# A change to a kernel

A Trainium2 kernel in raw Bass. Each change is traced through the code before it is run; then its result is given, and at the end why.

## The reference

~~~python
import jax, jax.numpy as jnp
from jax import lax
import numpy as np
D_MODEL = 1024
BATCH = 1
SEQ = 256
DEPTH = 2
N_MEM = 256
POOL_WINDOWS = (2, 4, 8, 16)
N_POOL_GROUPS = 4
POOL_WIDTH = D_MODEL // 2
POOL_GROUP = POOL_WIDTH // N_POOL_GROUPS
CONV_WIDTH = D_MODEL // 2
CONV_K = 3
N_XHEADS = 4
XHEAD_DIM = D_MODEL // N_XHEADS
D_FF = 2816
N_EXPERTS = 8
TOP_K = 2
D_FF_EXPERT = 3584
EPS = 1e-6
N_DENSE = (DEPTH + 1) // 2
N_MOE = DEPTH // 2
IN_WIDTH = POOL_WIDTH + 3 * CONV_WIDTH + 2 * D_MODEL
kernel_name = "hybrid_pool_shortconv_xattn_moe"
def rmsnorm(x, g):
    xf = x.astype(jnp.float32)
    y = xf * lax.rsqrt(jnp.mean(xf * xf, axis=-1, keepdims=True) + EPS)
    return (y * g.astype(jnp.float32)).astype(x.dtype)
def pool_mixer(u, w_group, scale):
    s = u.shape[1]
    uf = u.astype(jnp.float32)
    pos1 = jnp.arange(1, s + 1, dtype=jnp.float32)[None, :, None]
    outs = []
    for g, w in enumerate(POOL_WINDOWS):
        ug = uf[..., g * POOL_GROUP:(g + 1) * POOL_GROUP]
        cs = jnp.cumsum(ug, axis=1)
        lag = jnp.pad(cs, ((0, 0), (w, 0), (0, 0)))[:, :s]
        mean = (cs - lag) / jnp.minimum(pos1, float(w))
        outs.append(mean - ug)
    p = jnp.stack(outs, axis=2).astype(u.dtype)
    y = jnp.einsum('bsgc,gcd->bsgd', p, w_group)
    return y.reshape(u.shape) * scale
def short_conv(z, conv_w):
    s = z.shape[1]
    zp = jnp.pad(z, ((0, 0), (CONV_K - 1, 0), (0, 0)))
    y = conv_w[0] * zp[:, 0:s]
    for k in range(1, CONV_K):
        y = y + conv_w[k] * zp[:, k:k + s]
    return y
def cross_attention(h, mem_n, wq, wk, wv, wo):
    b, s, _ = h.shape
    m = mem_n.shape[1]
    q = (h @ wq).reshape(b, s, N_XHEADS, XHEAD_DIM)
    k = (mem_n @ wk).reshape(b, m, N_XHEADS, XHEAD_DIM)
    v = (mem_n @ wv).reshape(b, m, N_XHEADS, XHEAD_DIM)
    sc = jnp.einsum('bshd,bmhd->bhsm', q, k).astype(jnp.float32) * (XHEAD_DIM ** -0.5)
    p = jax.nn.softmax(sc, axis=-1).astype(v.dtype)
    o = jnp.einsum('bhsm,bmhd->bshd', p, v).reshape(b, s, D_MODEL)
    return o @ wo
def swiglu(h, wg, wu, wd):
    return (jax.nn.silu(h @ wg) * (h @ wu)) @ wd
def moe_ffn(h, w_router, wg, wu, wd):
    b, s, d = h.shape
    hf = h.reshape(b * s, d)
    logits = (hf @ w_router).astype(jnp.float32)
    topv, topi = lax.top_k(logits, TOP_K)
    wts = jax.nn.softmax(topv, axis=-1)
    gate = jnp.sum(jax.nn.one_hot(topi, N_EXPERTS, dtype=jnp.float32) * wts[..., None], axis=1)
    out = jnp.zeros_like(hf)
    for e in range(N_EXPERTS):
        out = out + gate[:, e:e + 1].astype(hf.dtype) * swiglu(hf, wg[e], wu[e], wd[e])
    return out.reshape(b, s, d)
def setup_inputs(seed: int = 0) -> dict:
    key = jax.random.key(seed)
    ks = jax.random.split(key, 32)
    f32 = jnp.float32
    def nrm(k, shape, fan_in):
        return jax.random.normal(k, shape, f32) * (fan_in ** -0.5)
    def gain(k, shape):
        return 1.0 + 0.05 * jax.random.normal(k, shape, f32)
    return {
        "x": jax.random.normal(ks[0], (BATCH, SEQ, D_MODEL), f32),
        "mem": jax.random.normal(ks[1], (BATCH, N_MEM, D_MODEL), f32),
        "g_mix": gain(ks[2], (DEPTH, D_MODEL)),
        "w_in": nrm(ks[3], (DEPTH, D_MODEL, IN_WIDTH), D_MODEL),
        "w_pool_group": nrm(ks[4], (DEPTH, N_POOL_GROUPS, POOL_GROUP, POOL_GROUP), POOL_GROUP),
        "pool_scale": gain(ks[5], (DEPTH, POOL_WIDTH)),
        "w_pool_out": nrm(ks[6], (DEPTH, POOL_WIDTH, D_MODEL), POOL_WIDTH),
        "conv_w": nrm(ks[7], (DEPTH, CONV_K, CONV_WIDTH), CONV_K),
        "w_conv_out": nrm(ks[8], (DEPTH, CONV_WIDTH, D_MODEL), CONV_WIDTH),
        "w_mix_out": nrm(ks[9], (DEPTH, D_MODEL, D_MODEL), D_MODEL),
        "g_xattn": gain(ks[10], (DEPTH, D_MODEL)),
        "g_mem": gain(ks[11], (DEPTH, D_MODEL)),
        "w_xq": nrm(ks[12], (DEPTH, D_MODEL, D_MODEL), D_MODEL),
        "w_xk": nrm(ks[13], (DEPTH, D_MODEL, D_MODEL), D_MODEL),
        "w_xv": nrm(ks[14], (DEPTH, D_MODEL, D_MODEL), D_MODEL),
        "w_xo": nrm(ks[15], (DEPTH, D_MODEL, D_MODEL), D_MODEL),
        "g_ffn": gain(ks[16], (DEPTH, D_MODEL)),
        "w_ff_gate": nrm(ks[17], (N_DENSE, D_MODEL, D_FF), D_MODEL),
        "w_ff_up": nrm(ks[18], (N_DENSE, D_MODEL, D_FF), D_MODEL),
        "w_ff_down": nrm(ks[19], (N_DENSE, D_FF, D_MODEL), D_FF),
        "w_router": nrm(ks[20], (N_MOE, D_MODEL, N_EXPERTS), D_MODEL),
        "w_e_gate": nrm(ks[21], (N_MOE, N_EXPERTS, D_MODEL, D_FF_EXPERT), D_MODEL),
        "w_e_up": nrm(ks[22], (N_MOE, N_EXPERTS, D_MODEL, D_FF_EXPERT), D_MODEL),
        "w_e_down": nrm(ks[23], (N_MOE, N_EXPERTS, D_FF_EXPERT, D_MODEL), D_FF_EXPERT),
        "g_final": gain(ks[24], (D_MODEL,)),
    }
def reference(x, mem, g_mix, w_in, w_pool_group, pool_scale, w_pool_out, conv_w, w_conv_out, w_mix_out,
              g_xattn, g_mem, w_xq, w_xk, w_xv, w_xo, g_ffn, w_ff_gate, w_ff_up, w_ff_down,
              w_router, w_e_gate, w_e_up, w_e_down, g_final):
    o_c = POOL_WIDTH
    o_b = o_c + CONV_WIDTH
    o_u = o_b + CONV_WIDTH
    o_g = o_u + CONV_WIDTH
    for l in range(DEPTH):
        h = rmsnorm(x, g_mix[l])
        z = h @ w_in[l]
        u_pool = z[..., :o_c]
        c_gate = z[..., o_c:o_b]
        b_gate = z[..., o_b:o_u]
        u_conv = z[..., o_u:o_g]
        gates = jax.nn.sigmoid(z[..., o_g:].astype(jnp.float32)).astype(x.dtype)
        y_pool = pool_mixer(u_pool, w_pool_group[l], pool_scale[l]) @ w_pool_out[l]
        y_conv = (b_gate * short_conv(c_gate * u_conv, conv_w[l])) @ w_conv_out[l]
        merged = gates[..., :D_MODEL] * y_pool + gates[..., D_MODEL:] * y_conv
        x = x + merged @ w_mix_out[l]
        h = rmsnorm(x, g_xattn[l])
        mem_n = rmsnorm(mem, g_mem[l])
        x = x + cross_attention(h, mem_n, w_xq[l], w_xk[l], w_xv[l], w_xo[l])
        h = rmsnorm(x, g_ffn[l])
        if l % 2 == 0:
            i = l // 2
            x = x + swiglu(h, w_ff_gate[i], w_ff_up[i], w_ff_down[i])
        else:
            i = l // 2
            x = x + moe_ffn(h, w_router[i], w_e_gate[i], w_e_up[i], w_e_down[i])
    return rmsnorm(x, g_final)
_drawn_inputs = setup_inputs
def setup_inputs(seed=0):
    import zlib
    import numpy as np
    out = dict(_drawn_inputs(seed))
    spreads = {}
    factors = {'g_xattn': 3.273, 'g_mem': 2.887}
    for name, (base, spread) in spreads.items():
        noise = np.random.default_rng([zlib.crc32(name.encode()), seed]).standard_normal(out[name].shape)
        drawn = base * np.exp(spread * noise) if base else spread * noise
        out[name] = __import__('jax').numpy.asarray(drawn.astype(out[name].dtype))
    for name, factor in factors.items():
        out[name] = (out[name] * factor).astype(out[name].dtype)
    return out
~~~

## The kernel

This version passes the check below. Parts that the changes do not touch are left out, as marked.

~~~python
import concourse.bass as bass
from concourse import mybir
F32 = mybir.dt.float32
F32R = mybir.dt.float32r
I32 = mybir.dt.int32
ALU = mybir.AluOpType
ACT = mybir.ActivationFunctionType
AX_X = mybir.AxisListType.X
P = 128
EPS = 1e-6
UNIT = 2048
RAW = 6
SPL = 3
SG = 3
CAP = 32 * SG
LOW = 32 * (SG - 1)
BIG = 3.0e38
HP = P // 2
QP = P // 4
FIRST = 7
# ... lines 21 to 24 left out
ROUNDS = 2
def trunk(nc, a, out):
    SEQ, D = a["x"].shape[1:]
    DEPTH = a["w_in"].shape[0]
    NT, KD = SEQ // P, D // P
    HALF = D // 2
    NG = HALF // P
    DFF = a["w_ff_gate"].shape[2]
    NE, DFE = a["w_e_gate"].shape[1], a["w_e_gate"].shape[3]
    NH = 4
    HD = D // NH
    C = 512
    WIDE = (512, 384)
    OVER = ROUNDS * NE
    COLS = NE - 1 + OVER + 1
    WINDOWS = (2, 4, 8, 16)
    PAD = max(WINDOWS)
    CK = a["conv_w"].shape[1]
    FH = DFF // 2
# ... lines 44 to 49 stand in the diff
        for k in range(0, kts, per):
            units.append((w, k, min(per, kts - k), col, cols))
    def add_square(w, chunks=(0, 1)):
# ... lines 53 to 79 left out
    U0 = len(units)
# ... lines 81 to 87 left out
    place_of = {}
    def place(name, shape, dt, where=None):
        size = 4
        for s in shape[1:]:
            size *= s
        if where is None:
            where = at["top"]
            at["top"] += (size + 63) // 64 * 64
        place_of[name] = where
        return nc.alloc_sbuf_tensor_at(name, shape, dt, offset=where)
# ... lines 98 to 102 left out
    kT = place("kT", [P, KD, SEQ], F32)
# ... lines 104 to 118 left out
    ring, ring_end = moe_top + 8192, at["top"]
    ident = place("ident", [P, P], F32)
# ... lines 121 to 127 left out
    rstd = place("rstd", [P, NORMS, NT], F32)
    mhalf = place("minus_half", [P, NT], F32)
    mx = place("max_s", [P, DEPTH, NH, NT], F32)
# ... lines 131 to 137 stand in the diff
    xm = place("mem_norm", [P, NT, D], F32, sc + 24576)
    rows = place("const_rows", [P, P], F32, sc + 8192)
    cg = place("c_gateT", [P, NG, SEQ], F32, sc)
    bg = place("b_gateT", [P, NG, SEQ], F32, sc + 4096)
    up = place("u_pool_pad", [P, NG, PAD + SEQ], F32, sc + 8192)
# ... lines 143 to 152 left out
    hg = place("h_tok", [P, NT, D], F32, place_of["kT"])
    m0 = moe_top
    def moe(name, shape, dt, region):
        t = place(name, shape, dt, region[0])
        n = 4
        for s in shape[1:]:
            n *= s
        region[0] += (n + 63) // 64 * 64
        assert region[0] <= region[1], name
        return t
    work = [m0, m0 + 6144]
    fixed = [m0 + 6144, m0 + 8192]
    small = [place_of["w_group"], place_of["w_group"] + 2048]
# ... lines 166 to 172 stand in the diff
    ones = moe("ones", [P, P], F32, fixed)
    wr2 = moe("w_rout_parts", [P, KD, 2 * NE], F32R, fixed)
    rev = moe("rev_index", [P, NT, NE], F32, small)
    rt = [moe(f"route{i}", [P, NT, NE], F32, small) for i in range(6)]
    rc = [moe(f"route_c{i}", [P, NT], F32, small) for i in range(9)]
    lgt = moe("logits", [P, NT, NE], F32, small)
    pos = moe("rank", [P, NT, NE], F32, small)
    gate = moe("gate", [P, NT, NE], F32, small)
    posv = moe("rank_of_visit", [P, NT, COLS], F32, small)
    gatev = moe("gate_of_visit", [P, NT, COLS], F32, small)
    above, within = [moe(f"rank_{n}", [P, NT, NE], F32, small) for n in ("above", "within")]
# ... lines 184 to 186 left out
    e_iota = moe("expert_iota", [P, NE], F32, tables)
    rank_of = moe("rank_of_visit_no", [P, NE], F32, tables)
    by_load = moe("rank_by_load", [P, NE], F32, tables)
    eid = moe("expert_of_visit", [P, NE], I32, tables)
    nvis = moe("last_visit", [P, 1], I32, tables)
    gc = moe("gate_slot", [P, 1], F32, tables)
    first_silu = moe("first_silu", [P, 1], F32, tables)
# ... lines 194 to 204 stand in the diff
    TURN = len(order)
    order += [("gate", 1, k) for k in range(4, KD)] + [("up", 1, k) for k in range(KD)]
    order += [("down", 0, k) for k in range(2, 8)] + [("down", 1, k) for k in range(4)]
    BODY = len(order)
    def first_of(w, g):
        return order.index((w, g, 0))
# ... lines 211 to 222 left out
    def covered(i):
        other = range(TURN, BODY) if i < TURN else range(TURN)
        return max(n for n in other if span[n][0] < span[i][1])
    names = """const_loaded mem_loaded mem_t1_loaded x_loaded wpg_loaded wrt_loaded gbc_loaded setup_done
        consts_done consts_used hi_ready lo_ready unit_used sumsq_ready rstd_ready xn_ready tp_done hi_evac
# ... lines 228 to 235 stand in the diff
        ctx.enter_context(nc.sbuf_tensor("arena", [P, arena_size // 4], F32))
        ps = ctx.enter_context(nc.psum_tensor("ps", [P, 8, 512], F32))
        s = {n: ctx.enter_context(nc.semaphore(n)) for n in names}
        raw_loaded = [ctx.enter_context(nc.semaphore(f"raw_loaded{i}")) for i in range(RAW)]
        moe_loaded = [ctx.enter_context(nc.semaphore(f"moe_loaded{i}")) for i in range(BODY)]
# ... lines 241 to 247 left out
        def bank(b):
            return ps[:, b, :]
# ... lines 250 to 254 left out
            return t[:, 0:nk * nn].rearrange("p (k n) -> p k n", k=nk)
        def cols(ap, c):
# ... lines 257 to 264 stand in the diff
        def groups_of(v):
            return SG - 1 if isinstance(v, int) and v in LIGHT else SG
        def landed(v):
            return every(v, 16, 16)
# ... lines 269 to 274 left out
        with nc.Block() as block:
            @block.sync
            def _(sp):
                def load_unit(u):
                    w, k, nk, col, nn = units[u]
                    if u >= RAW:
                        sp.wait_ge(s["lo_ready"], u - RAW + 1)
# ... lines 282 to 285 left out
                sp.dma_start(xm[:, 0, :], mem_rows[:, 0, :]).then_inc(s["mem_loaded"], 16)
                sp.dma_start(xm[:, 1:, :], mem_rows[:, 1:, :]).then_inc(s["mem_t1_loaded"], 16)
# ... lines 288 to 296 left out
                sp.dma_start(x[:], a["x"][0].rearrange("(t p) d -> p t d", p=P)).then_inc(s["x_loaded"], 16)
                load_unit(2)
# ... lines 299 to 304 stand in the diff
                        sp.dma_start(xm[:], mem_rows).then_inc(s["mem_loaded"], 16)
                        sp.wait_ge(s["group_done"], 1)
                        sp.dma_start(wpg[:], a["w_pool_group"][1].rearrange("g c d -> c g d")).then_inc(s["wpg_loaded"], 16)
                    load_unit(u)
                sp.wait_ge(s["merged_ready"], 2 * DEPTH)
                sp.dma_start(gbc[:], a["g_ffn"][1:2, :].broadcast_to([P, D])).then_inc(s["gbc_loaded"], 16)
                def load_expert_unit(i, e):
                    w, g, k = order[i]
                    if w == "down":
                        r, n = WIDE[g] // P, words(i) // D
                        q, part = divmod(k, r // n)
                        r0 = 4 * WIDE[0] * g + q * WIDE[g]
                        src = a["w_e_down"][0][bass.ds(e, 1), r0:r0 + WIDE[g], :].rearrange("e (p r) n -> p (e r) n", r=r)
                        src = src[:, part * n:(part + 1) * n, :]
                        dst = unit_t[i][:].rearrange("p (r n) -> p r n", n=D)
                    else:
                        c0 = 4 * WIDE[0] * g
                        src = a["w_e_" + w][0][bass.ds(e, 1), k * P:(k + 1) * P, c0:c0 + 4 * WIDE[g]].rearrange("e p n -> p e n")
                        dst = unit_t[i][:].rearrange("p (r n) -> p r n", r=1)
                    sp.dma_start(dst, src).then_inc(moe_loaded[i], 16)
# ... lines 325 to 333 stand in the diff
                        sp.wait_ge(s["unit_used"], mix_start[-1])
                    elif 3 <= block < 7:
                        sp.wait_ge(s["lo_ready"], U0 - RAW + block - 3 + 1)
                    elif block == 7:
                        sp.wait_ge(s["scores_done"], NH * DEPTH)
                    elif block == 8:
                        sp.wait_ge(s["o_done"], NH * DEPTH)
                    elif 12 <= block < 14:
                        sp.wait_ge(s["lo_ready"], U0 - 2 + block - 12 + 1)
                    elif 14 <= block < 20:
                        sp.wait_ge(s["unit_used"], U0 - SPL + (block - 14) // 2 + 1)
                    elif block == 20:
                        sp.wait_ge(s["unit_used"], U0)
                left = 0
                for i in range(TURN):
# ... lines 349 to 351 left out
                    load_expert_unit(i, FIRST)
                for i in range(TURN, BODY):
                    ring_wait(i, 0)
# ... lines 355 to 368 stand in the diff
            @block.gpsimd
            def _(pool):
                chain = [0]
                def link(ins):
                    chain[0] += 1
                    ins.then_inc(s["pool_chain"], 1)
                    pool.wait_ge(s["pool_chain"], chain[0])
                link(pool.memset(ident[:], 0.0))
                link(pool.affine_select(out=ident[:], in_=ident[:], compare_op=ALU.not_equal, fill=1.0, base=0,
                                        pattern=[[-1, P]], channel_multiplier=1))
                link(pool.memset(mhalf[:], -0.5))
                link(pool.iota(inv[:, :, :], pattern=[[0, NG], [1, PAD]], base=1, channel_multiplier=0,
# ... lines 381 to 386 stand in the diff
                    pool.wait_ge(s["sumsq_ready"], parts)
                    link(pool.tensor_tensor(sst[:, n, 0, :], ss[:, n, 0, :], ss[:, n, 1, :], ALU.add))
                    link(pool.tensor_scalar(sst[:, n, 1, :], sst[:, n, 0, :], 1.0 / D, EPS, ALU.mult, ALU.add))
                    pool.tensor_tensor(rstd[:, n, :], sst[:, n, 1, :], mhalf[:], ALU.pow).then_inc(s["rstd_ready"], 1)
                def pads(u_first):
                    pool.wait_ge(s["unit_used"], u_first + 1)
# ... lines 393 to 404 left out
                link(pool.iota(rev[:, :, :], pattern=[[0, NT], [-1, NE]], base=NE, channel_multiplier=0,
                               allow_small_or_imprecise_dtypes=True))
# ... lines 407 to 412 stand in the diff
                          allow_small_or_imprecise_dtypes=True)
                for v, r in enumerate(RANK_OF_VISIT):
                    link(pool.memset(rank_of[:, v:v + 1], float(r)))
                root(7, 32)
                def over_e(r):
                    return r.unsqueeze(1).to_broadcast([P, NE, NE])
                less, at_visit, prod = table
                count, key, cap, eidf, over, any_over, none_over = row
# ... lines 421 to 429 left out
                def total(dst, m):
                    link(pool.tensor_tensor(m[:, :, 0:4], m[:, :, 0:4], m[:, :, 4:8], ALU.add))
                    link(pool.tensor_tensor(m[:, :, 0:2], m[:, :, 0:2], m[:, :, 2:4], ALU.add))
                    link(pool.tensor_tensor(dst, m[:, :, 0], m[:, :, 1], ALU.add))
# ... lines 434 to 462 left out
                pool.wait_ge(s["s_ready"], 1)
# ... lines 464 to 466 left out
                for t in range(NT):
                    per_visit(posv[:, t, 0:NE], within[:, t, :])
                fill_columns(posv, float(CAP), above[:]).then_inc(s["table_ready"], 1)
                pool.wait_ge(s["gate_ready"], 1)
# ... lines 471 to 476 stand in the diff
                def copy(dst, src, scale=1.0):
                    return act.activation(dst, src, ACT.Copy, scale=scale)
                def split_to(u):
                    while p.u <= min(u, U0 - 1):
                        n = p.u
                        act.wait_ge(raw_loaded[n % RAW], 16 * (n // RAW + 1))
                        if n >= SPL:
                            act.wait_ge(s["unit_used"], n - SPL + 1)
                        size = units[n][2] * units[n][4]
                        copy(whi[n % SPL][:, 0:size], raw[n % RAW][:, 0:size]).then_inc(s["hi_ready"], 1)
# ... lines 487 to 504 left out
                def evac_norm(dst, row, lo=0, hi=KD // 2):
                    for kk in range(lo, hi):
                        act.wait_ge(s["tp_done"], p.q + 1)
                        src = bank(6 + p.q % 2).rearrange("p (k t) -> p k t", k=2)
# ... lines 509 to 548 left out
                for l in range(DEPTH):
# ... lines 550 to 659 left out
                    if l == 0:
# ... lines 661 to 667 left out
                        for f in range(2):
                            for i, (c0, n) in enumerate(FCH):
# ... lines 670 to 678 left out
                                copy(Fh[:, 4 * i:4 * i + nf, :], st2[i % 2][:, 0:nf, :]).then_inc(s["hi_evac"], 1)
# ... lines 680 to 689 left out
                        copy(cols(vv, 0), pair(p.c).rearrange("p (t n) -> p t n", t=NT)).then_inc(pair_free[p.c % 3], 1)
                        p.c += 1
                def gathered(v):
# ... lines 693 to 715 stand in the diff
                def act_t_copy(g, v, n_groups):
                    w = n_groups * WIDE[g]
                    act.wait_ge(s["t_done"], every(v, NG2, g + 1))
# ... lines 719 to 725 stand in the diff
                act.wait_ge(s["sel_ready"], 1)
                act.activation(rc[3][:], rc[2][:], ACT.Exp).then_inc(s["exp2_done"], 1)
                act.activation(first_silu[:], mhalf[:, 0:1], ACT.Silu)
                gathered(0)
                act.wait_ge(s["zero_done"], 1)
# ... lines 731 to 734 left out
                last = act.value_load(nvis[0:1, 0:1], min_val=NE - 1, max_val=NE - 1 + OVER)
# ... lines 736 to 740 left out
            def _(dve):
                p = At()
                chain = [0]
                def link(ins):
                    chain[0] += 1
                    ins.then_inc(s["dve_chain"], 1)
                    dve.wait_ge(s["dve_chain"], chain[0])
# ... lines 748 to 989 left out
                def first_max(src, top, hot, tmp, r):
                    link(dve.tensor_reduce(top[:], src, AX_X, ALU.max))
                    for t in range(NT):
                        last = dve.scalar_tensor_tensor(out=tmp[:, t, :], in0=src[:, t, :], scalar=top[:, t:t + 1],
# ... lines 994 to 996 left out
                    for t in range(NT):
                        last = dve.tensor_scalar(hot[:, t, :], rev[:, t, :], r[:, t:t + 1], None, ALU.is_equal)
                    link(last)
                first_max(lg, rc[0], rt[0], rt[1], rc[4])
                link(dve.scalar_tensor_tensor(out=rt[2][:], in0=rt[0][:], scalar=-BIG, in1=lg, op0=ALU.mult, op1=ALU.add))
                first_max(rt[2][:], rc[1], rt[3], rt[1], rc[5])
                dve.tensor_tensor(rt[4][:], rt[0][:], rt[3][:], ALU.add).then_inc(s["hot_ready"], 1)
# ... lines 1004 to 1036 stand in the diff
                    n = WIDE[g]
                    dve.wait_ge(s["unit_used"], every(v, BODY, U0 + end_of("up", g)))
                    dve.wait_ge(s["silu_ready"], every(v, NG2, g + 1))
# ... lines 1040 to 1068 stand in the diff
                link(dve.reciprocal(rc[5][:], rc[4][:]))
                link(dve.tensor_tensor(rc[6][:], rc[3][:], rc[5][:], ALU.mult))
                for t in range(NT):
                    last = dve.tensor_scalar(rt[5][:, t, :], rt[3][:, t, :], rc[6][:, t:t + 1], None, ALU.mult)
# ... lines 1073 to 1080 left out
                last = dve.value_load(nvis[0:1, 0:1], min_val=NE - 1, max_val=NE - 1 + OVER)
# ... lines 1082 to 1085 left out
            def _(pe):
# ... lines 1087 to 1093 left out
                def chunk_t(n_units, xs, ready, between=None):
                    take_pair()
                    o = tiles_of(p.c)
                    for j in range(n_units):
# ... lines 1098 to 1100 left out
                        for k in range(nk):
                            ready(k0 + k)
                            for d in range(nn // P):
                                for n, (wi, xi) in enumerate(PASSES):
                                    first = j == 0 and k == 0 and n == 0
                                    last = j == n_units - 1 and k == nk - 1 and n == 2
# ... lines 1107 to 1346 left out
                pe.matmul(bank(1)[:, 0:2 * NE], ones[:], both, start=True, stop=True).then_inc(s["count_done"], 1)
                def gather(n):
                    pe.wait_ge(s["s_ready"], n)
                    for k in range(KD):
                        o = bank(3 + k // 4)[:, (k % 4) * P:(k % 4 + 1) * P]
                        for t in range(NT):
                            ins = pe.matmul(o, hg[:, t, k * P:(k + 1) * P], S[:, t, :], start=t == 0, stop=t == NT - 1)
                        if k % 4 == 3:
                            ins.then_inc(s["g_done"], 1)
                def unit_landed(i, v):
                    pe.wait_ge(moe_loaded[i], landed(v))
                def gate_up(i, v, n_groups):
                    w_name, g, k = order[i]
                    n = WIDE[g]
                    b0 = 3 if w_name == "up" else 0
# ... lines 1362 to 1369 stand in the diff
                    if w_name == "gate" and g == 0 and k % 4 == 0:
                        pe.wait_ge(s[f"he{k // 4}_ready"], every(v, 1, 1))
# ... lines 1372 to 1376 left out
                    ins.then_inc(s["unit_used"], 1)
                def act_t_(g, v, n_groups):
                    pe.wait_ge(s["act_ready"], every(v, NG2, g + 1))
# ... lines 1380 to 1382 left out
                    ins.then_inc(s["t_done"], 1)
                def down(i, v, n_groups):
                    _, g, part = order[i]
# ... lines 1386 to 1391 stand in the diff
                    for k in range(n):
                        for h in range(n_groups):
                            lhs = aT[g][:, h * r + b0 + k, q0 * QP:(q0 + 1) * QP]
                            for q in range(4):
                                ins = pe.matmul(o[q * QP:(q + 1) * QP, h * 256:(h + 1) * 256], lhs,
                                                w[:, k, q * 256:(q + 1) * 256],
# ... lines 1398 to 1439 stand in the diff
                    visit(v)
                visit(last, groups_of(NE - 1), more=False)
        PIECES = [(c, t) for t in range(NT) for c in range(2)]
        with nc.Block() as block:
            @block.scalar
            def _(act):
                used = groups_of(NE - 1) * QP
# ... lines 1447 to 1449 left out
                ins.then_inc(s["tail_y32"], 1)
                for c, done in enumerate(("tail_y32", "tail_y32d")):
                    act.wait_ge(s[done], 1)
                    act.activation(yh[0:used, c * C:(c + 1) * C], y32[0:used, c * C:(c + 1) * C], ACT.Copy, scale=gc[0:used, 0:1]
                                   ).then_inc(s["tail_y"], 1)
                for n, (c, t) in enumerate(PIECES):
                    act.wait_ge(s["tail_x"], n + 1)
                    act.activation(xn[:, t, c * C:(c + 1) * C], x[:, t, c * C:(c + 1) * C], ACT.Square,
                                   accum_out=ss[:, 8, c, t:t + 1]).then_inc(s["tail_ss"], 1)
# ... lines 1459 to 1462 left out
            def _(dve):
                used = groups_of(NE - 1) * QP
# ... lines 1465 to 1473 left out
                for n, (c, t) in enumerate(PIECES):
                    dve.wait_ge(s["tail_sc"], n + 1)
                    xs = x[:, t, c * C:(c + 1) * C]
                    dve.tensor_tensor(xs, xs, bank(n), ALU.add).then_inc(s["tail_x"], 1)
# ... lines 1478 to 1526 left out
~~~

## The check

Each version is built for the chip and then run in the instruction-level simulator with its race detector on. The run must end, and the outputs must be finite and agree with the reference within bounds. A version can fail by a data race, a semaphore race, a deadlock, NaN or inf, wrong values, a read of memory that it has not written, or a refusal by the build. The simulator fills memory that was never written with NaN and refuses most reads of bytes that still belong to an earlier tile.

## Change 1, to the kernel above

~~~diff
--- before.py
+++ after.py
@@ -44,6 +44,10 @@
     FT = FH // P
     FCH = [(c, min(C, FH - c)) for c in range(0, FH, C)]
     assert NT == 2 and KD == 8 and NG == 4 and DEPTH == 2 and FH % P == 0 and DFE == 4 * sum(WIDE)
+    h_rows_dram = nc.dram_tensor("h_by_visit", [COLS * CAP, D], F32, kind="Internal").ap()
+    y_rows_dram = nc.dram_tensor("y_by_visit", [COLS * CAP, D], F32, kind="Internal").ap()
+    h_visit = h_rows_dram.rearrange("(v r) d -> v r d", r=CAP)
+    y_visit = y_rows_dram.rearrange("(v r) d -> v r d", r=CAP)
     units = []
     def add_units(w, kts, col, cols):
         per = UNIT // cols if cols == C else 4
@@ -131,7 +135,7 @@
     nmx = place("neg_max", [P, DEPTH, NH, NT], F32)
     sm = place("sum_s", [P, DEPTH, NH, NT], F32)
     rs = place("rsum_s", [P, DEPTH, NH, NT], F32)
-    place("act_tok1", [P, C], F32)
+    zeros = place("act_tok1", [P, C], F32)
     assert at["top"] <= nc.sbuf_usable_end, (at["top"], nc.sbuf_usable_end)
     arena_size = at["top"] - nc.sbuf_base
     xn = place("x_norm", [P, NT, D], F32, sc)
@@ -166,7 +170,8 @@
     tables = [place_of["act_tok1"], place_of["act_tok1"] + 2048]
     late = [place_of["a_hi"], place_of["a_hi"] + 8192]
     act_t = moe("act_tok", [P, SG * WIDE[0]], F32, work)
-    y32 = place("y_slots", [P, D], F32, m0)
+    hrow = place("h_slot_rows", [P, D], F32, place_of["kT"])
+    y32 = place("y_slots", [P, D], F32, place_of["kT"] + 4096)
     gbc = place("g_rows", [P, D], F32, m0)
     iota = moe("iota_slots", [P, P], F32, fixed)
     tri = moe("strict_upper", [P, P], F32, fixed)
@@ -194,11 +199,20 @@
     he = moe("h_slots", [P, KD, CAP], F32, late)
     S = moe("sel_tok", [P, NT, P], F32, late)
     ST = moe("sel_slot", [P, SEQ], F32R, late)
+    visit_no, visit_of, own_row, over_row = [moe(f"row_part{i}", [P, NE], F32, late) for i in range(4)]
+    row_in, row_over = [moe(f"row_of_pick{i}", [P, NT, NE], F32, late) for i in range(2)]
+    row_of = moe("row_of", [P, 2, NT], F32, late)
+    before_last = moe("before_last", [P, 2, NT], F32, late)
+    pick_gate = moe("gate_of_pick", [P, 2, NT], F32, late)
+    h_row = moe("h_row_index", [P, 2, NT], I32, late)
+    y_row = moe("y_row_index", [P, 2, NT], I32, late)
     yh = place("y_hi", [P, D], F32R, place_of["mem_hi"])
     yl = place("y_lo", [P, D], F32R, place_of["mem_hi"] + 4096)
     aT = [place("actT", [P, SG * WIDE[0] // P, P], F32, place_of["mem_lo"]),
           place("actT_end", [P, SG * WIDE[1] // P, P], F32, m0)]
     gfin = place("g_final_rows", [P, D], F32, ring)
+    picked = place("y_of_pick", [P, 2, NT, D], F32, ring + 6144)
+    PICKED_UNIT = 25
     order = []
     order += [("gate", 0, k) for k in range(KD)] + [("up", 0, k) for k in range(KD)]
     order += [("gate", 1, k) for k in range(4)] + [("down", 0, k) for k in range(2)]
@@ -228,8 +242,8 @@
         pads_ready pooled_ready group_done conv_ready yc_ready merged_f merged_ready scores_done max_ready
         exp_done probs_ready o_done o_ready ff_ready dve_chain pool_chain wrh_ready wrl_ready
         x_half count_done hg_ready logits_done hot_ready gatev_ready sel_ready rank_done exp2_done visits_ready count_ready eid_ready table_ready gate_ready
-        zero_done t_done g_done sc_done ts_done silu_ready he0_ready he1_ready yact_done ydve_done yhi_ready act_ready
-        actT_ready y_ready xadd_done st_ready s_ready tail_y32 tail_y32d tail_y tail_yl tail_sc tail_x tail_ss tail_r
+        zero_done h_zeroed h_stored h_loaded y_stored row_done picked_loaded pick_ready t_done g_done ts_done silu_ready he0_ready he1_ready yact_done ydve_done act_ready
+        actT_ready st_ready s_ready last_s_ready tail_y32 tail_y32d tail_y tail_yl tail_sc tail_x tail_ss tail_r
         tail_xg tail_o tail_o1 gfin_loaded stored""".split()
     import contextlib
     with contextlib.ExitStack() as ctx:
@@ -257,8 +271,8 @@
             return ap[:, :, c * C:(c + 1) * C]
         NG2 = len(WIDE)
         T_AFTER = (end_of("up", 0) + 1, end_of("up", 1) + 1)
-        SCATTER_AFTER, SCATTER_BANKS = 2, (3, 4, 6, 7)
-        ST_AFTER = first_of("up", 0) - 1
+        ST_AFTER = first_of("up", 1) - 1
+        Y_AFTER = TURN + 3
         GATHER_AFTER = BODY - 2
         def every(v, per, n):
             return v * per + n
@@ -299,6 +313,10 @@
                 load_unit(3)
                 sp.dma_start(wpg[:], a["w_pool_group"][0].rearrange("g c d -> c g d")).then_inc(s["wpg_loaded"], 16)
                 sp.dma_start(wrt[:], a["w_router"][0].rearrange("(k p) e -> p k e", p=P)).then_inc(s["wrt_loaded"], 16)
+                sp.wait_ge(s["setup_done"], 1)
+                for v in (NE - 1, COLS - 1):
+                    sp.dma_start(h_visit[v, 0:LOW, :].rearrange("r (c n) -> (r c) n", n=C), zeros[:]).then_inc(s["h_zeroed"], 16)
+                sp.dma_start(y_visit[COLS - 1, 0:LOW, :].rearrange("r (c n) -> (r c) n", n=C), zeros[:]).then_inc(s["y_stored"], 16)
                 for u in range(4, U0):
                     if u == q_start[0] + 4:
                         sp.wait_ge(s["merged_ready"], 2)
@@ -325,9 +343,24 @@
                 def ring_wait(i, v):
                     n = covered(i) - (BODY if i < TURN else 0)
                     sp.wait_ge(s["unit_used"], every(v, BODY, U0 + n + 1))
-                def load(e, v):
+                def load_rows(v, n_groups):
+                    sp.wait_ge(s["h_stored"], 16 * 2 * NT)
+                    n = n_groups * QP
+                    src = h_visit[bass.ds(v, 1), 0:n, :].rearrange("v r d -> r (v d)")
+                    sp.dma_start(hrow[0:n, :], src).then_inc(s["h_loaded"], 16)
+                def store_rows(v, n_groups):
+                    for done in ("yact_done", "ydve_done"):
+                        sp.wait_ge(s[done], every(v, 1, 0))
+                    n = n_groups * QP
+                    dst = y_visit[bass.ds(v - 1, 1), 0:n, :].rearrange("v r d -> r (v d)")
+                    sp.dma_start(dst, y32[0:n, :]).then_inc(s["y_stored"], 16)
+                def load(e, v, n_groups=SG, after_groups=SG):
                     for i in range(BODY):
                         ring_wait(i, v)
+                        if i == 0:
+                            load_rows(v, n_groups)
+                        elif i == Y_AFTER:
+                            store_rows(v, after_groups)
                         load_expert_unit(i, e)
                 def trunk_left(block):
                     if block == 1:
@@ -355,14 +388,15 @@
                     load_expert_unit(i, FIRST)
                 sp.wait_ge(s["eid_ready"], 1)
                 for v in range(1, NE - 1):
-                    load(sp.value_load(eid[0:1, v:v + 1], min_val=0, max_val=NE - 1), v)
+                    load(sp.value_load(eid[0:1, v:v + 1], min_val=0, max_val=NE - 1), v,
+                         groups_of(v), groups_of(v - 1))
                 sp.wait_ge(s["visits_ready"], 1)
                 last = sp.value_load(nvis[0:1, 0:1], min_val=NE - 1, max_val=NE - 1 + OVER)
                 with sp.If(last > NE - 1):
                     for r in range(ROUNDS):
                         with sp.Fori(0, NE) as e:
                             load(e, e + (NE - 1 + r * NE))
-                load(sp.value_load(eid[0:1, NE - 1:NE], min_val=0, max_val=NE - 1), last)
+                load(sp.value_load(eid[0:1, NE - 1:NE], min_val=0, max_val=NE - 1), last, groups_of(NE - 1))
                 sp.wait_ge(s["unit_used"], every(last, BODY, U0 + TURN + 1))
                 sp.dma_start(gfin[:], a["g_final"].rearrange("(a d) -> a d", a=1).broadcast_to([P, D])
                              ).then_inc(s["gfin_loaded"], 16)
@@ -381,6 +415,7 @@
                                allow_small_or_imprecise_dtypes=True))
                 for g, w in enumerate(WINDOWS):
                     link(pool.tensor_scalar(inv[:, g, :], inv[:, g, :], float(w), None, ALU.min))
+                link(pool.memset(zeros[:], 0.0))
                 pool.memset(rows[ROWS:, :], 0.0).then_inc(s["setup_done"], 1)
                 pool.wait_ge(s["setup_done"], 1)
                 def root(n, parts):
@@ -407,6 +442,8 @@
                 link(pool.memset(ones[:], 1.0))
                 link(pool.affine_select(out=tri[:], in_=ones[:], compare_op=ALU.is_gt, fill=0.0, base=0,
                                         pattern=[[1, P]], channel_multiplier=-1))
+                pool.wait_ge(s["h_zeroed"], 16 * 2)
+                pool.wait_ge(s["y_stored"], 16)
                 pool.memset(iota[:, CAP:], -float(NE * SEQ))
                 pool.memset(gc[:], 0.0).then_inc(s["setup_done"], 1)
                 pool.iota(e_iota[:, :], pattern=[[1, NE]], base=0, channel_multiplier=0,
@@ -471,6 +508,55 @@
                 for t in range(NT):
                     per_visit(gatev[:, t, 0:NE], gate[:, t, :])
                 fill_columns(gatev, 0.0, gate[:]).then_inc(s["gatev_ready"], 1)
+                pool.wait_ge(s["gatev_ready"], 1)
+                def over_t(r):
+                    return r[:].unsqueeze(1).to_broadcast([P, NT, NE])
+                link(pool.tensor_copy(visit_no[:], e_iota[:]))
+                link(pool.tensor_scalar(visit_no[:, NE - 1:NE], any_over[:, 0:1], float(OVER), float(NE - 1), ALU.mult, ALU.add))
+                link(pool.tensor_tensor(prod[:], at_visit[:].rearrange("p v e -> p e v"), over_e(visit_no[:]), ALU.mult))
+                total(visit_of[:], prod)
+                link(pool.tensor_scalar(own_row[:], visit_of[:], float(CAP), -1.0, ALU.mult, ALU.add))
+                link(pool.tensor_scalar(over_row[:], e_iota[:], float(CAP), float((NE - 1) * CAP - 1), ALU.mult, ALU.add))
+                link(pool.tensor_scalar(row_over[:], above[:], float(CAP), float((NE - 1) * CAP), ALU.is_gt, ALU.mult))
+                link(pool.tensor_tensor(row_over[:], row_over[:], above[:], ALU.add))
+                link(pool.tensor_tensor(row_over[:], row_over[:], over_t(over_row), ALU.add))
+                link(pool.tensor_tensor(row_in[:], pos[:], over_t(own_row), ALU.add))
+                link(pool.tensor_tensor(row_over[:], row_over[:], row_in[:], ALU.subtract))
+                link(pool.tensor_scalar(within[:], above[:], 0.0, None, ALU.is_gt))
+                link(pool.tensor_tensor(row_over[:], row_over[:], within[:], ALU.mult))
+                link(pool.tensor_tensor(row_in[:], row_in[:], row_over[:], ALU.add))
+                for c, hot in enumerate((rt[0], rt[3])):
+                    link(pool.tensor_tensor(row_over[:], row_in[:], hot[:], ALU.mult))
+                    for n in (4, 2):
+                        link(pool.tensor_tensor(row_over[:, :, 0:n], row_over[:, :, 0:n], row_over[:, :, n:2 * n], ALU.add))
+                    link(pool.tensor_tensor(row_of[:, c, :], row_over[:, :, 0], row_over[:, :, 1], ALU.add))
+                pool.tensor_copy(h_row[:], row_of[:]).then_inc(s["row_done"], 1)
+                pool.wait_ge(s["row_done"], 1)
+                for c in range(2):
+                    for t in range(NT):
+                        pool.indirect_dma_start(h_rows_dram[:, :], bass.IndirectOffsetOnAxis(ap=h_row[:, c, t:t + 1], axis=0),
+                                                hg[:, t, :], None).then_inc(s["h_stored"], 16)
+                link(pool.tensor_scalar(key[:, 0:1], visit_no[:, NE - 1:NE], float(CAP), None, ALU.mult))
+                flat_row = row_of[:].rearrange("p c t -> p (c t)")
+                link(pool.tensor_tensor(before_last[:].rearrange("p c t -> p (c t)"), flat_row,
+                                        key[:, 0:1].to_broadcast([P, 2 * NT]), ALU.subtract))
+                link(pool.tensor_scalar(before_last[:], before_last[:], 0.0, None, ALU.is_lt))
+                for c, g in enumerate((rc[5], rc[6])):
+                    link(pool.tensor_tensor(pick_gate[:, c, :], g[:], before_last[:, c, :], ALU.mult))
+                no_row = float((COLS - 1) * CAP)
+                link(pool.tensor_scalar(row_of[:], row_of[:], no_row, None, ALU.subtract))
+                link(pool.tensor_tensor(row_of[:], row_of[:], before_last[:], ALU.mult))
+                link(pool.tensor_scalar(row_of[:], row_of[:], no_row, None, ALU.add))
+                last = pool.value_load(nvis[0:1, 0:1], min_val=NE - 1, max_val=NE - 1 + OVER)
+                pool.wait_ge(s["unit_used"], every(last, BODY, U0 + PICKED_UNIT + 1))
+                pool.wait_ge(s["y_stored"], every(last, 16, 16))
+                pool.tensor_copy(y_row[:], row_of[:]).then_inc(s["row_done"], 1)
+                pool.wait_ge(s["row_done"], 2)
+                for c in range(2):
+                    for t in range(NT):
+                        pool.indirect_dma_start(picked[:, c, t, :], None, y_rows_dram[:, :],
+                                                bass.IndirectOffsetOnAxis(ap=y_row[:, c, t:t + 1], axis=0)
+                                                ).then_inc(s["picked_loaded"], 16)
             @block.scalar
             def _(act):
                 p = At()
@@ -693,23 +779,19 @@
                     act.wait_ge(s["g_done"], every(v, 2, 1))
                     copy(he[:, 0:4, :], bank(3).rearrange("p (k c) -> p k c", c=P)[:, :, 0:CAP]
                          ).then_inc(s["he0_ready"], 1)
-                def y_hi(v, n_groups):
-                    used = n_groups * QP
+                def y_out(v, n_groups):
                     act.wait_ge(s["unit_used"], every(v, BODY, U0))
+                    if not isinstance(v, int) or v > 1:
+                        act.wait_ge(s["y_stored"], every(v, 16, 0))
                     for q in range(2):
                         for g in range(n_groups):
                             ins = copy(y_rows(g, q), y_piece(g, q))
                     ins.then_inc(s["yact_done"], 1)
-                    for c, done in enumerate(("yact_done", "ydve_done")):
-                        act.wait_ge(s[done], every(v, 1, 1))
-                        copy(yh[0:used, c * C:(c + 1) * C], y32[0:used, c * C:(c + 1) * C], gc[0:used, 0:1]).then_inc(s["yhi_ready"], 1)
                 def silu(g, v, n_groups):
                     n = WIDE[g]
                     act.wait_ge(s["unit_used"], every(v, BODY, U0 + end_of("gate", g)))
                     if g:
                         act.wait_ge(s["t_done"], every(v, NG2, g))
-                    else:
-                        act.wait_ge(s["y_ready"], every(v, 2, 2))
                     act.activation(act_t[:, 0:n_groups * n].rearrange("p (h b c) -> p h b c", h=n_groups, c=P),
                                    ps[:, 0:n_groups, 0:n].rearrange("p h (c b) -> p h b c", c=P), ACT.Silu
                                    ).then_inc(s["silu_ready"], 1)
@@ -719,7 +801,8 @@
                     copy(aT[g][:].rearrange("p f c -> p (f c)")[:, 0:w],
                          ps[:, 3:6, :].rearrange("p a b -> p (a b)")[:, 0:w]).then_inc(s["actT_ready"], 1)
                 def visit(v, n_groups=SG, after_groups=SG):
-                    y_hi(v, after_groups)
+                    if not isinstance(v, int) or v:
+                        y_out(v, after_groups)
                     for g in range(NG2):
                         silu(g, v, n_groups)
                         act_t_copy(g, v, n_groups)
@@ -1004,33 +1087,24 @@
                 h_rows(1)
                 link(dve.tensor_tensor(rc[8][:], rc[1][:], rc[0][:], ALU.subtract))
                 dve.tensor_tensor(rc[2][:], rc[8][:], rstd[:, NORMS - 2, :], ALU.mult).then_inc(s["sel_ready"], 1)
-                def select(n, ranks):
+                def select(n, ranks, ready):
                     for t in range(NT):
                         ins = dve.tensor_scalar(S[:, t, :], iota[:], ranks[:, t, n], None, ALU.is_equal)
-                    ins.then_inc(s["s_ready"], 1)
+                    ins.then_inc(s[ready], 1)
                 def gathered(v):
                     dve.wait_ge(s["g_done"], every(v, 2, 2))
                     dve.tensor_copy(he[:, 4:, :], bank(4).rearrange("p (k c) -> p k c", c=P)[:, :, 0:CAP]
                                     ).then_inc(s["he1_ready"], 1)
-                def y_lo(v, n_groups):
-                    used = n_groups * QP
+                def y_out(v, n_groups):
                     dve.wait_ge(s["unit_used"], every(v, BODY, U0))
+                    if not isinstance(v, int) or v > 1:
+                        dve.wait_ge(s["y_stored"], every(v, 16, 0))
                     for q in range(2, 4):
                         for g in range(n_groups):
                             ins = dve.tensor_copy(y_rows(g, q), y_piece(g, q))
                     ins.then_inc(s["ydve_done"], 1)
-                    for c in range(2):
-                        cc = slice(c * C, (c + 1) * C)
-                        dve.wait_ge(s["yhi_ready"], every(v, 2, c + 1))
-                        dve.scalar_tensor_tensor(out=yl[0:used, cc], in0=y32[0:used, cc], scalar=gc[0:used, 0:1],
-                                                 in1=yh[0:used, cc].bitcast(F32), op0=ALU.mult, op1=ALU.subtract).then_inc(s["y_ready"], 1)
-                def add_piece(n, v):
-                    dve.wait_ge(s["sc_done"], every(v, 4, n + 1))
-                    t, c = n // 2, n % 2
-                    xs = x[:, t, c * C:(c + 1) * C]
-                    dve.tensor_tensor(xs, xs, bank(SCATTER_BANKS[n]), ALU.add).then_inc(s["xadd_done"], 1)
-                def slot_rows(v):
-                    dve.wait_ge(s["ts_done"], every(v, 1, 1))
+                def slot_rows():
+                    dve.wait_ge(s["ts_done"], 1)
                     dve.tensor_copy(ST[:], bank(5)[:, 0:SEQ])
                     dve.tensor_copy(gc[:], bank(5)[:, SEQ:SEQ + 1]).then_inc(s["st_ready"], 1)
                 def act_rows(g, v, n_groups):
@@ -1040,29 +1114,39 @@
                     rows_ = act_t[:, 0:n_groups * n].rearrange("p (h b c) -> p h b c", h=n_groups, c=P)
                     dve.tensor_tensor(rows_, rows_, ps[:, 3:3 + n_groups, 0:n].rearrange("p h (c b) -> p h b c", c=P),
                                       ALU.mult).then_inc(s["act_ready"], 1)
+                def add_picked():
+                    dve.wait_ge(s["row_done"], 2)
+                    dve.wait_ge(s["picked_loaded"], 16 * 2 * NT)
+                    for c in range(2):
+                        for t in range(NT):
+                            last_add = dve.scalar_tensor_tensor(out=x[:, t, :], in0=picked[:, c, t, :], scalar=pick_gate[:, c, t:t + 1],
+                                                                in1=x[:, t, :], op0=ALU.mult, op1=ALU.add)
+                        link(last_add)
                 def visit(v, n_groups=SG, after_groups=SG, more=True):
-                    y_lo(v, after_groups)
-                    for n in range(4):
-                        add_piece(n, v)
-                    slot_rows(v)
+                    if not isinstance(v, int) or v:
+                        y_out(v, after_groups)
+                    if not more:
+                        dve.wait_ge(s["table_ready"], 1)
+                        select(bass.ds(v, 1), posv, "last_s_ready")
                     act_rows(0, v, n_groups)
-                    if more:
-                        dve.wait_ge(s["table_ready"], 1)
-                        select(bass.ds(every(v, 1, 1), 1), posv)
+                    if not more:
+                        slot_rows()
                     act_rows(1, v, n_groups)
                     if more:
                         gathered(every(v, 1, 1))
+                    else:
+                        add_picked()
                 dve.wait_ge(s["rank_done"], 1)
                 rk = bank(0)[:, 0:NT * NE].rearrange("p (t e) -> p t e", t=NT)
                 link(dve.scalar_tensor_tensor(out=pos[:], in0=rk, scalar=1.0, in1=rt[4][:], op0=ALU.add,
                                               op1=ALU.mult))
-                select(slice(FIRST, FIRST + 1), pos)
+                select(slice(FIRST, FIRST + 1), pos, "s_ready")
                 dve.wait_ge(s["count_done"], 1)
                 dve.tensor_copy(rt[1][:], bank(1)[:, 0:NT * NE].rearrange("p (t e) -> p t e", t=NT)
                                 ).then_inc(s["count_ready"], 1)
                 for y in (yh, yl):
-                    dve.memset(y[CAP:, :].bitcast(F32), 0.0)
-                dve.memset(ps[:, 6:8, :], 0.0).then_inc(s["zero_done"], 1)
+                    ins = dve.memset(y[LOW:, :].bitcast(F32), 0.0)
+                ins.then_inc(s["zero_done"], 1)
                 gathered(0)
                 dve.wait_ge(s["exp2_done"], 1)
                 link(dve.tensor_scalar(rc[4][:], rc[3][:], 1.0, None, ALU.add))
@@ -1362,8 +1446,7 @@
                     if k == 0 and w_name == "gate" and g:
                         pe.wait_ge(s["silu_ready"], every(v, NG2, g))
                     elif k == 0 and w_name == "up" and g == 0:
-                        pe.wait_ge(s["xadd_done"], every(v, 4, 4))
-                        pe.wait_ge(s["st_ready"], every(v, 1, 1))
+                        pe.wait_ge(s["he1_ready"], every(v, 1, 1))
                     elif k == 0 and w_name == "up":
                         pe.wait_ge(s["actT_ready"], every(v, NG2, g))
                     unit_landed(i, v)
@@ -1386,6 +1469,9 @@
                     r, n = WIDE[g] // P, words(i) // D
                     q0, b0 = divmod(part * n, r)
                     pe.wait_ge(s["actT_ready"], every(v, NG2, g + 1))
+                    if g == 0 and part == 0:
+                        for done in ("yact_done", "ydve_done"):
+                            pe.wait_ge(s[done], every(v, 1, 0))
                     unit_landed(i, v)
                     w = unit_t[i][:].rearrange("p (r n) -> p r n", n=D)
                     o = ps[:, 6:8, :].rearrange("p a b -> p (a b)")
@@ -1398,42 +1484,42 @@
                                                 start=g == 0 and part == 0 and k == 0 and h % 2 == 0,
                                                 stop=i == BODY - 1 and k == n - 1, skip_group_check=True)
                     ins.then_inc(s["unit_used"], 1)
-                def scatter(v):
-                    pe.wait_ge(s["he1_ready"], every(v, 1, 1))
-                    pe.wait_ge(s["y_ready"], every(v, 2, 2))
-                    for n, b in enumerate(SCATTER_BANKS):
-                        t, c = n // 2, n % 2
-                        for m, y in enumerate((yh, yl)):
-                            ins = pe.matmul(bank(b), ST[:, t * P:(t + 1) * P], y[:, c * C:(c + 1) * C],
-                                            start=m == 0, stop=m == 1)
-                        ins.then_inc(s["sc_done"], 1)
                 def slot_t(v):
                     pe.wait_ge(s["gatev_ready"], 1)
+                    pe.wait_ge(s["last_s_ready"], 1)
                     for t in range(NT):
                         pe.transpose(bank(5)[:, t * P:(t + 1) * P], S[:, t, :], ident[:])
                     for t in range(NT):
                         ins = pe.matmul(bank(5)[:, SEQ:SEQ + 1], S[:, t, :],
-                                        gatev[:, t, bass.ds(every(v, 1, 0), 1)], start=t == 0, stop=t == NT - 1)
+                                        gatev[:, t, bass.ds(v, 1)], start=t == 0, stop=t == NT - 1)
                     ins.then_inc(s["ts_done"], 1)
+                def rows_t(v, n_groups):
+                    pe.wait_ge(s["h_loaded"], every(v, 16, 0))
+                    n = n_groups * QP
+                    for k in range(KD):
+                        o = bank(3 + k // 4)[:, (k % 4) * P:(k % 4) * P + n]
+                        ins = pe.transpose(o, hrow[0:n, k * P:(k + 1) * P], ident[0:n, 0:n])
+                        if k % 4 == 3:
+                            ins.then_inc(s["g_done"], 1)
                 keep_clock(4)
                 pe.wait_ge(s["hg_ready"], NT)
                 gather(1)
                 pe.wait_ge(s["zero_done"], 1)
                 pe.wait_ge(s["count_ready"], 1)
-                def visit(v, n_groups=SG, more=True):
+                def visit(v, n_groups=SG, next_groups=SG, more=True):
                     for i in range(BODY):
+                        if i == ST_AFTER + 1 and not more:
+                            pe.wait_ge(s["st_ready"], 1)
                         (down if order[i][0] == "down" else gate_up)(i, v, n_groups)
-                        if i == SCATTER_AFTER:
-                            scatter(v)
-                        if i == ST_AFTER:
+                        if i == ST_AFTER and not more:
                             slot_t(v)
                         for g in range(NG2):
                             if i == T_AFTER[g]:
                                 act_t_(g, v, n_groups)
                         if more and i == GATHER_AFTER:
-                            gather(every(v, 1, 2))
+                            rows_t(every(v, 1, 1), next_groups)
                 for v in range(STEADY):
-                    visit(v, groups_of(v))
+                    visit(v, groups_of(v), groups_of(v + 1))
                 pe.wait_ge(s["visits_ready"], 1)
                 last = pe.value_load(nvis[0:1, 0:1], min_val=NE - 1, max_val=NE - 1 + OVER)
                 with pe.Fori(STEADY, last) as v:
~~~

### Trace

1. Inventory, in diff order.
- Two Internal DRAM tensors, `h_rows_dram` and `y_rows_dram`, each of `COLS * CAP` rows. COLS = 7+16+1 = 24, CAP = 96, LOW = 64.
- `act_tok1` gains the name `zeros`. `hrow` is placed at `kT`, and `y32` moves from `m0` to `kT`+4096.
- Row tables go into `late`, `picked` at `ring`+6144. New semaphores appear; `sc_done`, `y_ready`, `yhi_ready` and `xadd_done` go.
- SP: zero stores, `load_rows`, `store_rows`.
- Pool: `zeros` memset, row indices, scatter of `hg`, gather into `picked`.
- ACT and DVE: `y_out` replaces hi/lo splitting and the adds. `select` and `slot_rows` run only for the last visit. `add_picked` is new. The memset of banks 6 and 7 is removed.
- PE: `rows_t` replaces later gathers, `scatter` is gone, `slot_t` runs only in the last visit.

2. Does `late` overflow? he 3072, S 1024, ST 1024 make 5120. Four row parts add 256, two picks 128, five small tiles 320, total 5824 against 8192. It fits.

3. `hrow` and `y32` cover `hg` (8192 bytes at `kT`). Can they overwrite it early? `load_rows(1)` waits `h_stored` 16*4 = 64, so the four scatters have read `hg`. Its `ring_wait(0, 1)` needs a unit of visit 0, which PE issues after `gather(1)`. The first `y_out` waits for the last unit of visit 0, and PE passes `rows_t(1)`, with its wait on `h_loaded`, before that unit. Ordered.

4. `y_stored` counts: the initial store gives 16, `store_rows(1)` 32. `y_out(2)` waits 32; a middle visit 5 waits 80 = 16 + 4*16; the final Pool wait is 16*last+16, reached by `store_rows(last)`. Pool waits for the initial 16 before it produces `eid_ready`, so no later store can supply that first count. At v = 1, `yact_done` and `ydve_done` each reach 1, as `store_rows(1)` asks.

5. Is there a cycle? SP loads the next rows at i = 0 of `load(v+1)`, after a unit of the preceding visit selected by `covered(0)`. PE needs them after unit BODY-2 = 42. The span table is left out; with ring start shared by unit 22 the needed unit is early in the second half. `store_rows` at i = 25 needs `y_out(v)`, which needs only visit v-1's units and the earlier store. PE's `down` at unit 20 waits for the same copies. No cycle shows.

6. PSUM. `rows_t` writes banks 3 and 4 after a `down` that waited for `actT_ready`, so the ACT copy of banks 3 to 5 is finished. "up" g = 0 now waits `he1_ready`, and `he0_ready` is awaited on the gate side. `slot_t` writes bank 5 at i = 25, after that same copy; `st_ready` is awaited before unit 26. Banks 6 and 7 are protected by `yact_done` and `ydve_done` before `down` part 0, whose `start` comes at h = 0 and h = 2, one per bank. Bank accesses close.

7. `zeros`: [128, 512] equals 64 rows of 1024 regrouped. The Pool memset is before `setup_done` 1, SP waits on it, and Pool waits 32 and 16 before rewriting the tables region. Whether any left-out line uses `act_tok1` in the trunk does not show.

8. `picked` is 4*1024*4 = 16384 bytes at `ring`+6144, ending at +22528. Second-half units of 6144 bytes put 23, 24 and 25 there, up to +24576. The wait `U0 + PICKED_UNIT + 1` includes unit 25. It is consistent with `gfin` over unit 22.

9. Row index: own row = visit*96 - 1 + (rank+1), the right slot. An overflow with `above` = 97 gives (7+e)*96 + 672 + 96 = (15+e)*96, the second round's first row. Picks of the last visit get gate 0 and row 23*96, which is zeroed. `rc[5]` and `rc[6]` are the two softmax weights.

10. Who writes every row that `load_rows` reads? The writers of `h_rows_dram` are `for v in (NE - 1, COLS - 1)` with rows 0:64 of visits 7 and 23, and the four scatters. The scatters write one row per token and pick: 2*2*128 = 512 rows, over eight experts, mean 64 per expert. The reads are `src = h_visit[bass.ds(v, 1), 0:n, :]` with n = 96, or 64 for a light visit.

11. Take visit 2 with n = 96 and an expert holding, say, 75 picks. Rows 192..266 are scattered, rows 267..287 have no writer. A visit from 1 to 6 escapes only if its expert fills all n rows. Visits 0 to 6 together hold at most 512 picks, and heavy ones of exactly 96 are improbable in every one of them. Old `gather` built empty slots as exact zeros through S; that cover went with it.

12. Does a later line confine the damage? The last visit multiplies all slots through ST, and its 64 rows are zeroed, so the gap was avoided there. For the others the unfilled rows would be NaN in `hrow`, if the DMA that reads them is let through. `pe.transpose(o, hrow[0:n, ...], ident[0:n, 0:n])` reads them. The Trainium skill on TensorE gives the transpose as `in.T @ identity`; if evaluated as a product, 0*NaN would spread to every slot. If passed through unchanged, NaN stays in its slot's row through SiLU and `down`, and the picks never index it. Either way bytes no instruction wrote are read by DMA.

13. Remaining question: four scatters to one DRAM tensor are in flight together. Their rows are distinct by construction, since each slot has one pick, so no bytes truly overlap; how finely the detector sees indirect rows is not shown.

14. Forecast: the semaphore and slot accounting closes. The unfilled rows of `h_by_visit` are read at the first `load_rows` whose expert does not fill its slots, on every schedule. The check names a read of unwritten memory as a failure; NaN on the way is the next way to describe it. A pass would need the simulator to tolerate NaN in unused slots through DMA and transpose.

Verdict before the run: it reads memory that it has not written, or goes out of bounds (chance of passing: 36 in 100).

### Result

The version produced NaN or inf.

~~~text
NonfiniteError: h_by_visit has 12288 nan elements, 18.75%
~~~

## Trying a fix

Steps 10 and 11 found this. In the message, 12288 elements are 12 rows of D = 1024, and 18.75% makes the region 64 rows: a light `load_rows` read with 52 rows filled. Zeroing all of `h_rows_dram` before the scatters covers every visit, overflow visits included.

~~~diff
--- before.py
+++ after.py
@@ -315,6 +315,6 @@
                 sp.dma_start(wrt[:], a["w_router"][0].rearrange("(k p) e -> p k e", p=P)).then_inc(s["wrt_loaded"], 16)
                 sp.wait_ge(s["setup_done"], 1)
-                for v in (NE - 1, COLS - 1):
-                    sp.dma_start(h_visit[v, 0:LOW, :].rearrange("r (c n) -> (r c) n", n=C), zeros[:]).then_inc(s["h_zeroed"], 16)
+                for r0 in range(0, COLS * CAP, LOW):
+                    sp.dma_start(h_rows_dram[r0:r0 + LOW, :].rearrange("r (c n) -> (r c) n", n=C), zeros[:]).then_inc(s["h_zeroed"], 16)
                 sp.dma_start(y_visit[COLS - 1, 0:LOW, :].rearrange("r (c n) -> (r c) n", n=C), zeros[:]).then_inc(s["y_stored"], 16)
                 for u in range(4, U0):
@@ -443,5 +443,5 @@
                 link(pool.affine_select(out=tri[:], in_=ones[:], compare_op=ALU.is_gt, fill=0.0, base=0,
                                         pattern=[[1, P]], channel_multiplier=-1))
-                pool.wait_ge(s["h_zeroed"], 16 * 2)
+                pool.wait_ge(s["h_zeroed"], 16 * (COLS * CAP // LOW))
                 pool.wait_ge(s["y_stored"], 16)
                 pool.memset(iota[:, CAP:], -float(NE * SEQ))
~~~

The tensor has 24 * 96 = 2304 rows, exactly 36 blocks of 64, so no row stays unwritten. Pool waits for all 576 counts before it reuses the `zeros` region and before the scatters, which keeps both orders. The main risk is a hidden second fault: the gather names all of `y_rows_dram`, whose unused rows stay unwritten although no pick indexes them. The later overflow and final paths are also still untested. Chance of passing: 66 in 100.

The patched version passed the check.

The pass confirms that zero-filled rows remove the fault. The gather also passed, although its source names all of `y_rows_dram` and that tensor keeps unwritten rows. Nothing shows that the run reached an overflow visit, and the patched version was not run on a chip. The patch cures the fault and keeps the DRAM route. It gives up the small fill: 36 zero stores replace two, ahead of `load_unit(4)`, visit 0's unread rows included.

## Why change 1 failed

The rule comes from the check: apart from the kernel's inputs, a DMA may read only bytes that an instruction has written, and here that means each row of `h_visit` that `load_rows` names, whether a pick indexes it or not. Before the change `gather` built the slots as a product with S, so an empty slot came out as a true zero. Nothing on the path through `h_rows_dram` gave that zero except in rows 0 to 63 of visits 7 and 23.

On a chip those rows hold leftover bytes. Each slot's result stays in its own row and no pick indexes an empty slot, so finite leftovers do no harm as long as what is computed from them stays finite too. Whether a leftover NaN would spread through `pe.transpose` is left open here. Chip not run.

The trace in hindsight. The forecast was right in its cause, and steps 10 and 11 decided it: the writers of `h_rows_dram` were listed and set against the rows that `load_rows` reads. One phrase of step 1 is false: `select` does not run only for the last visit, since `select(slice(FIRST, FIRST + 1), pos, "s_ready")` still builds S for visit 0. No later step rests on that phrase. Step 11's 75 picks in a 96-row visit were an example; the reported access is a light one. The failing run settles step 14's doubt: NaN in unused slots is not tolerated. It leaves open step 12's two readings of the transpose. The patched version's pass shows that step 13's four scatters in flight drew no objection. Step 5 rested on the left-out span table, step 8 on left-out unit placement, step 9 on the left-out code that fills `above`.

To carry over. When an on-chip selection that yields zeros for empty slots is replaced by an indirect scatter to DRAM and a dense read back, compare the rows written with the rows read, visit by visit, and look for a zero fill ordered before the scatter.
